# A change to a kernel

A Trainium2 kernel in Tile. Each change is traced through the code before it is run; then its result is given, and at the end why.

## The inputs

From the reference program:

~~~python
D_MODEL = 1024
BATCH = 1
SEQ = 1024
DEPTH = 2
CHUNK = 64
N_MIXERS = 3
ALPHA = (2.0 * DEPTH) ** 0.25
BETA = (8.0 * DEPTH) ** -0.25
LN_EPS = 1e-5
RMS_EPS = 1e-6
SC_WIDTH = 3
MLA_HEADS = 8
QK_NOPE = 128
QK_ROPE = 64
V_HEAD = 128
Q_LORA = 3 * D_MODEL // 8
KV_LORA = D_MODEL // 4
ROPE_THETA = 10000.0
Q_BLOCK = 128
CONF_WIDTH = 31
D_FF = 4 * D_MODEL
N_A = len(range(0, DEPTH, N_MIXERS))
N_B = len(range(1, DEPTH, N_MIXERS))
N_C = len(range(2, DEPTH, N_MIXERS))
kernel_name = "hybrid_chunk_causal_deepnorm_trunk"
_drawn_inputs = setup_inputs
def setup_inputs(seed: int = 0) -> dict:
    key = jax.random.key(seed)
    ks = iter(jax.random.split(key, 40))
    D = D_MODEL
    gain = lambda shape: 1.0 + 0.02 * jax.random.normal(next(ks), shape, jnp.float32)
    bias = lambda shape: 0.02 * jax.random.normal(next(ks), shape, jnp.float32)
    return {
        "x": jax.random.normal(next(ks), (BATCH, SEQ, D), jnp.float32),
        "sc_w_in": _normal(next(ks), (N_A, D, 3 * D), D),
        "sc_conv_w": _normal(next(ks), (N_A, SC_WIDTH, D), SC_WIDTH),
        "sc_w_out": _normal(next(ks), (N_A, D, D), D, BETA),
        "mla_w_dq": _normal(next(ks), (N_B, D, Q_LORA), D),
        "mla_g_q": gain((N_B, Q_LORA)),
        "mla_w_uq": _normal(next(ks), (N_B, Q_LORA, MLA_HEADS * (QK_NOPE + QK_ROPE)), Q_LORA),
        "mla_w_dkv": _normal(next(ks), (N_B, D, KV_LORA + QK_ROPE), D),
        "mla_g_kv": gain((N_B, KV_LORA)),
        "mla_w_uk": _normal(next(ks), (N_B, KV_LORA, MLA_HEADS, QK_NOPE), KV_LORA),
        "mla_w_uv": _normal(next(ks), (N_B, KV_LORA, MLA_HEADS, V_HEAD), KV_LORA, BETA),
        "mla_w_o": _normal(next(ks), (N_B, MLA_HEADS * V_HEAD, D), MLA_HEADS * V_HEAD, BETA),
        "cf_w_pw1": _normal(next(ks), (N_C, D, 2 * D), D),
        "cf_b_pw1": bias((N_C, 2 * D)),
        "cf_dw_w": _normal(next(ks), (N_C, CONF_WIDTH, D), CONF_WIDTH),
        "cf_dw_b": bias((N_C, D)),
        "cf_norm_g": gain((N_C, D)),
        "cf_norm_b": bias((N_C, D)),
        "cf_w_pw2": _normal(next(ks), (N_C, D, D), D, BETA),
        "cf_b_pw2": bias((N_C, D)),
        "ff_w1": _normal(next(ks), (DEPTH, D, D_FF), D, BETA),
        "ff_w2": _normal(next(ks), (DEPTH, D_FF, D), D_FF, BETA),
        "ln_mix_g": gain((DEPTH, D)),
        "ln_mix_b": bias((DEPTH, D)),
        "ln_ff_g": gain((DEPTH, D)),
        "ln_ff_b": bias((DEPTH, D)),
    }
def setup_inputs(seed=0):
    import zlib
    import numpy as np
    out = dict(_drawn_inputs(seed))
    spreads = {}
    factors = {'mla_w_dq': 3.478,
     'mla_g_q': 8.0,
     'mla_w_uq': 3.49,
     'mla_w_dkv': 2.8,
     'mla_g_kv': 8.0,
     'mla_w_uk': 3.812}
    for name, (base, spread) in spreads.items():
        noise = np.random.default_rng([zlib.crc32(name.encode()), seed]).standard_normal(out[name].shape)
        drawn = base * np.exp(spread * noise) if base else spread * noise
        out[name] = __import__('jax').numpy.asarray(drawn.astype(out[name].dtype))
    for name, factor in factors.items():
        out[name] = (out[name] * factor).astype(out[name].dtype)
    return out
~~~

## The kernel

This version passes the check below.

~~~python
import concourse.bass as bass
import concourse.tile as tile
from concourse import mybir
from concourse.masks import make_identity
from concourse._compat import with_exitstack
F32 = mybir.dt.float32
F32R = mybir.dt.float32r
AF = mybir.ActivationFunctionType
ALU = mybir.AluOpType
AX = mybir.AxisListType
P = 128
T = 1024
D = 1024
NT = T // P
NK = D // P
HB = 512
HEADS = 8
DEPTH = 2
ALPHA = (2.0 * DEPTH) ** 0.25
LN_EPS = 1e-5
RMS_EPS = 1e-6
Q_LORA = 384
KV_LORA = 256
DFF = 4096
NF = DFF // P
SCALE = (128 + 64) ** -0.5
NEG = -3.0e38
GV_LN = 0
GV_CONV = 48
GV_GQ = 72
GV_GKV = 75
GV_N = 77
@with_exitstack
def trunk_kernel(ctx, tc, x, xT, w_sci, w_sco, w_lat, w_qk, w_rv, w_o, w_f1, w_f2, gvec, grow, rope, out):
    nc = tc.nc
    sb = ctx.enter_context(tc.tile_pool(name="sb", bufs=1))
    banks = []
    nb = [8]
    def psum(name):
        return tc.tile_pool(name=name, bufs=1, space=bass.MemoryType.PSUM, reuse_waits="tile")
    dr = ctx.enter_context(tc.tile_pool(name="dr", bufs=1, space=bass.MemoryType.DRAM))
    work = []
    def stage_pool(name):
        pool = tc.tile_pool(name=name, bufs=1, reuse_waits="tile")
        work.append(pool.__enter__())
        return pool
    NACT = 34
    def act1(dtype=F32R):
        return sb.tile([P, 2 * HB], dtype, tag="act", bufs=NACT, name="act")
    def act():
        t = act1()
        return t[:, 0:HB], t[:, HB:2 * HB]
    def tmp(w=T):
        return work[-1].tile([P, w], F32, tag="tmp", bufs=4, name="tmp")
    def row(w=HB):
        return work[-1].tile([P, w], F32, tag="row", bufs=4, name="row")
    def stat(w=8):
        return sb.tile([P, w], F32, tag="stat", bufs=10, name="stat")
    def xrt():
        return act1(F32)
    def psA():
        return banks[-1].tile([P, T], F32, tag="pA", bufs=2, name="pA")
    def psB():
        return banks[-1].tile([P, HB], F32, tag="pB", bufs=nb[0], name="pB")
    def split(src, hi, lo):
        nc.scalar.copy(hi, src)
        nc.vector.tensor_tensor(lo, src, hi.bitcast(F32), op=ALU.subtract)
    def wpair():
        t = work[-1].tile([P, 2 * T], F32R, tag="w", bufs=5, name="w")
        return t[:, 0:T], t[:, T:2 * T]
    def hbt():
        return work[-1].tile([P, HB], F32, tag="half", bufs=19, name="half")
    def fpair():
        t = work[-1].tile([P, 2 * HB], F32R, tag="fp", bufs=8, name="fp")
        return t[:, 0:HB], t[:, HB:2 * HB]
    def piece(src, w=T):
        wh, wl = wpair()
        for a in range(0, w, HB):
            b = min(w, a + HB)
            raw = work[-1].tile([P, HB], F32, tag="raw", bufs=2, name="raw")
            nc.sync.dma_start(raw[:, 0:b - a], src[:, a:b])
            split(raw[:, 0:b - a], wh[:, a:b], wl[:, a:b])
        return wh, wl
    def mm3(ps, lhs, rhs, first, last, go_on=False):
        (lh, ll), (rh, rl) = lhs, rhs
        nc.tensor.matmul(ps, lh, rh, start=first, stop=False, skip_group_check=go_on)
        nc.tensor.matmul(ps, lh, rl, start=False, stop=False, skip_group_check=go_on)
        nc.tensor.matmul(ps, ll, rh, start=False, stop=last, skip_group_check=go_on)
    def cols(pr, a, b):
        return pr[0][:, a:b], pr[1][:, a:b]
    ident = sb.tile([P, P], F32, name="ident")
    make_identity(nc, ident)
    ones = sb.tile([P, 1], F32, name="ones")
    nc.vector.memset(ones, 1.0)
    gv = sb.tile([P, GV_N], F32, name="gv")
    nc.gpsimd.dma_start(gv, gvec)
    eps = sb.tile([P, 1], F32, name="eps")
    nc.vector.memset(eps, LN_EPS)
    warm = stat()
    nc.scalar.activation(warm[:, 0:1], eps, AF.Sqrt)
    def proj(ps, wp, k0, nk, rhs):
        for k in range(nk):
            mm3(ps, cols(wp, k0 + k * P, k0 + (k + 1) * P), rhs[k], k == 0, k == nk - 1)
    def token_out(t, lhs, wps, xr, first):
        n = len(lhs)
        c = slice((t % 4) * P, (t % 4 + 1) * P)
        for d in range(2):
            s = slice(d * HB, (d + 1) * HB)
            ps = psB()
            for i in range(n):
                lh, ll = lhs[i]
                mm3(ps, (lh[:, c], ll[:, c]), cols(wps[i], d * HB, (d + 1) * HB), i == 0, i == n - 1)
            if first:
                nc.vector.scalar_tensor_tensor(xr[:, s], xr[:, s], ALPHA, ps, op0=ALU.mult, op1=ALU.add)
            else:
                nc.vector.tensor_tensor(xr[:, s], xr[:, s], ps, op=ALU.add)
    def newton(r, v, t):
        nc.vector.tensor_tensor(t, r, r, op=ALU.mult)
        nc.vector.tensor_tensor(t, t, v, op=ALU.mult)
        nc.vector.tensor_scalar(t, t, -0.5, 1.5, op0=ALU.mult, op1=ALU.add)
        nc.vector.tensor_tensor(r, r, t, op=ALU.mult)
    def ln_half(xr, s, d):
        st = s[:, 0:12].rearrange("p (a b) -> p a b", a=2)
        nc.vector.bn_stats(st[:, d], xr[:, d * HB:(d + 1) * HB])
    def ln_stats(xr, s=None, d=0):
        cols = (0, 1) if s is None else (d,)
        s = stat(24) if s is None else s
        st = s[:, 0:12].rearrange("p (a b) -> p a b", a=2)
        for d in cols:
            nc.vector.bn_stats(st[:, d], xr[:, d * HB:(d + 1) * HB])
        mv = s[:, 12:14]
        nc.vector.bn_aggr(mv, st)
        var, r, t = mv[:, 1:2], s[:, 14:15], s[:, 15:16]
        nc.scalar.activation(t, var, AF.Sqrt, bias=eps)
        nc.vector.reciprocal(r, t)
        nc.vector.tensor_scalar(t, var, LN_EPS, r, op0=ALU.add, op1=ALU.mult)
        nc.vector.tensor_scalar(t, t, r, -0.5, op0=ALU.mult, op1=ALU.mult)
        nc.vector.tensor_scalar(r, t, 1.5, r, op0=ALU.add, op1=ALU.mult)
        return mv[:, 0:1], r, s
    def ln_z(xr, s=None, d=0):
        mu, r, _ = ln_stats(xr, s, d)
        nc.vector.tensor_scalar(xr, xr, mu, r, op0=ALU.subtract, op1=ALU.mult)
    def ln_T(l, half, k, xrs, y, cut):
        ps = psB()
        for j in range(4):
            nc.tensor.transpose(ps[:, j * P:(j + 1) * P], xrs[half * 4 + j][:, k * P:(k + 1) * P], ident)
        nc.scalar.activation(y, ps, AF.Identity, scale=gv[:, l * 16 + k:l * 16 + k + 1],
                             bias=gv[:, l * 16 + 8 + k:l * 16 + 9 + k])
        if not cut:
            return None
        h, lo = act()
        split(y, h, lo)
        return h, lo
    def ln_rows(l, new=row):
        gr = []
        for i in range(2):
            for d in range(2):
                r = new()
                nc.gpsimd.dma_start(r, grow[2 * l + i:2 * l + i + 1, d * HB:(d + 1) * HB].broadcast_to([P, HB]))
                gr.append(r)
        return gr
    def ln_affine(xr, gr, engs):
        for d in range(2):
            s = slice(d * HB, (d + 1) * HB)
            engs[d].tensor_tensor(xr[:, s], xr[:, s], gr[d], op=ALU.mult)
            engs[d].tensor_tensor(xr[:, s], xr[:, s], gr[2 + d], op=ALU.add)
    class Stage:
        def __init__(self, keep):
            self.xt = [[None] * NK, [None] * NK]
            self.keep = keep
            self.y = [None] * NK
            self.todo = []
        def pump(self, n):
            for _ in range(min(n, len(self.todo))):
                self.todo.pop(0)()
        def add_T(self, l, half, xrs, order=range(NK)):
            def mk(k):
                def f():
                    if self.keep:
                        if self.y[k] is None:
                            self.y[k] = act1(F32)
                        y = self.y[k][:, half * HB:(half + 1) * HB]
                    else:
                        y = act1(F32)[:, 0:HB]
                    self.xt[half][k] = ln_T(l, half, k, xrs, y, not (self.keep and half and k < 4))
                return f
            self.todo += [mk(k) for k in order]
    def last_chunk(l, lhs_of, wps, xrs, first, zs):
        st = Stage(True)
        for t in range(NT):
            token_out(t, lhs_of(t), wps, xrs[t], first)
            ln_z(xrs[t])
            nc.gpsimd.dma_start(zs[t * P:(t + 1) * P], xrs[t])
            if t == 3:
                st.add_T(l, 0, xrs)
            if t > 3:
                st.pump(4)
        st.add_T(l, 1, xrs, (4, 0, 5, 1, 6, 2, 7, 3))
        return st
    NPAIR = NF // 2
    LEAD = 4
    def weight_sums(r, s1):
        (a11, a12), (a21, a22) = [(a[:, 0:HB], a[:, HB:T]) for a in r]
        nc.gpsimd.tensor_tensor(s1, a21, a22, op=ALU.add)
        nc.gpsimd.tensor_tensor(a21, a11, a21, op=ALU.subtract)
        nc.gpsimd.tensor_tensor(a11, s1, a11, op=ALU.subtract)
        nc.gpsimd.tensor_tensor(a12, a12, a11, op=ALU.subtract)
    def lead_sums(l, p, ws, after=None):
        r = [act1(F32), act1(F32)]
        s1 = hbt() if after is None else act1(F32)[:, 0:HB]
        for i in range(2):
            if after is not None:
                nc.vector.tensor_copy(r[i][:, 0:1], after)
            nc.gpsimd.dma_start(r[i], w_f1[l, p + NPAIR * i])
        weight_sums(r, s1)
        nc.gpsimd.dma_start(ws[:, 0:T], r[0])
        nc.gpsimd.dma_start(ws[:, T:T + HB], r[1][:, 0:HB])
        nc.gpsimd.dma_start(ws[:, T + HB:2 * T], s1)
    AHEAD = 6
    AHEAD2 = 4
    def ffn(l, lnl, st, zs, xa, hs, ws, out_l, finish, early=None):
        xc = {1: st.xt[0][0:4], 2: st.xt[0][4:8]}
        raw = {}
        s1w = {}
        held = {}
        def load(p):
            raw[p] = [act1(F32) for _ in range(1 if p < LEAD else 2)]
            for i, r in enumerate(raw[p]):
                nc.sync.dma_start(r, w_f1[l, p + NPAIR * i])
        def sums(p):
            s1w[p] = hbt()
            weight_sums(raw[p], s1w[p])
        def fetch(p, k):
            if k == 3:
                raw[p] = [act1(F32), None]
                nc.sync.dma_start(raw[p][0], ws[p][:, 0:T])
            else:
                raw[p][1] = act1(F32)
                nc.sync.dma_start(raw[p][1][:, 0:HB], ws[p][:, T:T + HB])
                nc.sync.dma_start(raw[p][1][:, HB:T], w_f1[l, p + NPAIR, :, HB:T])
                s1w[p] = hbt()
                nc.sync.dma_start(s1w[p], ws[p][:, T + HB:2 * T])
        def operand(p, k):
            src = s1w[p] if k == 5 else raw[p][k in (4, 7)]
            if k != 5:
                src = src[:, 0:HB] if k in (1, 6, 7) else src[:, HB:T]
            wh, wl = fpair()
            split(src, wh, wl)
            return wh, wl
        seq = [(p, k) for p in range(LEAD) for k in (1, 2)] + [(p, 3) for p in range(LEAD)]
        seq += [(p, k) for p in range(LEAD) for k in (6, 7, 5, 4)]
        seq += [(p, k) for p in range(LEAD, NPAIR) for k in (1, 2, 6, 7, 5, 3, 4)]
        ready = {}
        def ahead(n):
            while seq and len(ready) < n:
                p, k = seq.pop(0)
                if p not in raw:
                    load(p)
                if p < LEAD and k in (3, 6):
                    fetch(p, k)
                elif k == 6:
                    sums(p)
                ready[p, k] = operand(p, k)
            if not seq:
                ahead2(AHEAD - len(ready))
        chores = []
        def chore(k):
            while len(xc.get(k, ())) < 4:
                chores.pop(0)()
        def product(p, k):
            ahead(AHEAD)
            chore(k)
            wp = ready.pop((p, k))
            ps = psB()
            for j in range(4):
                mm3(ps, cols(wp, j * P, (j + 1) * P), xc[k][j], j == 0, j == 3)
            return ps
        def add(o, a, b, op=ALU.add):
            nc.vector.tensor_tensor(o, a, b, op=op)
        def begin(p):
            s1 = hbt()
            nc.scalar.copy(s1, product(p, 1))
            c11 = hbt()
            add(c11, s1, product(p, 2))
            held[p] = [s1, c11, None]
        def rest(p):
            s1, c11, c12 = held.pop(p)
            ps = product(p, 6)
            if c12 is None:
                u2 = s1
                add(u2, s1, ps)
                u3 = hbt()
                add(u3, u2, product(p, 7))
                ps = product(p, 5)
                add(u2, u2, ps)
                c22 = hbt()
                add(c22, u3, ps)
                add(u2, u2, product(p, 3))
                c12 = u2
            else:
                add(c12, c12, ps)
                u3 = s1
                add(u3, s1, ps)
                add(u3, u3, product(p, 7))
                ps = product(p, 5)
                add(c12, c12, ps)
                c22 = hbt()
                add(c22, u3, ps)
            c21 = u3
            add(c21, u3, product(p, 4), ALU.subtract)
            a11, a21, a12, a22 = c11, c12, c21, c22
            for a in (a11, a21, a22, a12):
                nc.scalar.activation(a, a, AF.Relu)
                nc.scalar.activation(a, a, AF.Square)
            s1 = hbt()
            add(s1, a21, a22)
            s2 = hbt()
            add(s2, s1, a11, ALU.subtract)
            s3 = a21
            add(s3, a11, a21, ALU.subtract)
            s4 = hbt()
            add(s4, a12, s2, ALU.subtract)
            for k, a in ((1, a11), (4, a22), (5, s1), (6, s2), (7, s3), (2, a12), (3, s4)):
                (nc.sync if p < NPAIR - 1 else nc.gpsimd).dma_start(hs[k, p], a)
        def block(k, j):
            return {11: st.y[j][:, 0:HB], 12: st.y[j][:, HB:T],
                    21: st.y[j + 4][:, 0:HB], 22: st.y[j + 4][:, HB:T]}[k]
        def combine(j):
            add(block(12, j), block(22, j), block(12, j), ALU.subtract)
            add(block(11, j), block(12, j), block(11, j))
        def cut(k, b, j):
            h, lo = act()
            split(block(b, j), h, lo)
            xc.setdefault(k, []).append((h, lo))
        def diff(k, b, j):
            a = (22, 11) if k == 5 else (11, 21)
            add(block(b, j), block(a[0], j), block(a[1], j), ALU.subtract)
            cut(k, b, j)
        chores += [lambda j=j: combine(j) for j in range(4)]
        chores += [lambda j=j: cut(6, 11, j) for j in range(4)] + [lambda j=j: cut(7, 12, j) for j in range(4)]
        chores += [lambda j=j: diff(5, 22, j) for j in range(4)] + [lambda j=j: diff(4, 21, j) for j in range(4)]
        for p in range(LEAD):
            load(p)
        for p, n in enumerate((4, 4, 0, 0)):
            begin(p)
            st.pump(n)
            if p:
                for _ in range(2 if p < 3 else 4):
                    chores.pop(0)()
        st.pump(len(st.todo))
        xc[3] = st.xt[1][4:8]
        for p in range(LEAD):
            held[p][2] = hbt()
            add(held[p][2], held[p][0], product(p, 3))
            for _ in range(2):
                chores.pop(0)()
        order2 = (1, 2, 5, 6, 3, 7, 4)
        seq2 = [(k, p) for k in order2 for p in range(NPAIR)]
        ready2 = {}
        ta, tb = {}, {}
        def part(d, p):
            if p // 2 not in d:
                d[p // 2] = act1(F32)
            return d[p // 2][:, (p % 2) * HB:(p % 2 + 1) * HB]
        lring, nleft = [], [0]
        def left(k, p, js):
            if not lring:
                lring.extend(hbt() for _ in range(6))
            n = len(js) * P
            th, tl = fpair()
            hr = lring[nleft[0] % len(lring)][:, 0:n]
            nleft[0] += 1
            nc.sync.dma_start(hr, hs[k, p][:, js[0] * P:js[0] * P + n])
            split(hr, th[:, 0:n], tl[:, 0:n])
            return th, tl
        def second(k, p):
            def block2(r, c):
                return w_f2[l, p + NPAIR * r, :, c * HB:(c + 1) * HB]
            hh = hl = None
            if k != 4:
                hr = hbt()
                nc.sync.dma_start(hr, hs[k, p])
                hh, hl = act()
                split(hr, hh, hl)
            w = hbt() if k == 2 else part(tb if k in (3, 7) else ta, p)
            if k in (1, 2, 3):
                nc.sync.dma_start(w, block2(*{1: (0, 0), 2: (1, 0), 3: (1, 1)}[k]))
            wp = act() if k == 4 else fpair()
            split(w, *wp)
            if k in (2, 5, 6, 3):
                v = hbt()
                nc.sync.dma_start(v, block2(*{2: (0, 1), 5: (1, 1), 6: (1, 0), 3: (0, 1)}[k]))
                t = part(tb if k == 3 else ta, p)
                nc.vector.tensor_tensor(t, *((t, v) if k == 3 else (v, t)), op=ALU.subtract)
            return hh, hl, wp
        def ahead2(n):
            while seq2 and len(ready2) < n:
                ready2[seq2[0]] = second(*seq2[0])
                seq2.pop(0)
        xrs = []
        gr = []
        def affine(t):
            if not gr:
                gr.extend(ln_rows(lnl, hbt))
            xr = xrt()
            nc.sync.dma_start(xr, zs[t * P:(t + 1) * P])
            ln_affine(xr, gr, (nc.gpsimd, nc.gpsimd))
            nc.sync.dma_start(xa[t * P:(t + 1) * P], xr)
        def residual(t):
            xr = xrt()
            nc.sync.dma_start(xr, xa[t * P:(t + 1) * P])
            xrs.append(xr)
        for p in range(NPAIR):
            if p >= LEAD:
                begin(p)
            if 5 <= p < 5 + NT:
                affine(p - 5)
            rest(p)
        st2 = Stage(False)
        quad = {1: (0, 0), 2: (0, 0), 5: (1, 1), 6: (0, 1), 3: (0, 1), 7: (1, 1), 4: (1, 0)}
        early_s = {}
        def done(k, j, ps):
            i, d = quad[k]
            o = xrs[4 * i + j][:, d * HB:(d + 1) * HB]
            if k in (1, 5, 6, 4):
                nc.vector.scalar_tensor_tensor(o, o, ALPHA, ps, op0=ALU.mult, op1=ALU.add)
            else:
                nc.vector.tensor_tensor(o, o, ps, op=ALU.add)
        def half_stats(t, d):
            early_s[t] = stat(24)
            ln_half(xrs[t], early_s[t], d)
        post = []
        X = Y = None
        for k in order2[:-1]:
            if k == 1:
                X = [psB() for _ in range(4)]
            elif k in (2, 5):
                Y = [psB() for _ in range(4)]
            pss = X if k in (1, 6, 7) else Y
            for p in range(NPAIR):
                ahead2(AHEAD2)
                hh, hl, wp = ready2.pop((k, p))
                for j in range(4):
                    c = slice(j * P, (j + 1) * P)
                    mm3(pss[j], (hh[:, c], hl[:, c]), wp, p == 0 and k in (1, 2, 5), p == NPAIR - 1,
                        k in (6, 3, 7))
                if k == 1 and 4 <= p < 4 + NT:
                    residual(p - 4)
                if k == 5 and p < 4:
                    half_stats(p, 0)
                if k == 7 and p % (2 if out_l else 4) == 1 and post:
                    post.pop(0)()
                elif k == 7:
                    st2.pump(1)
            ahead2(AHEAD2)
            for j in range(4):
                done(k, j, pss[j])
            if k == 3:
                Y = pss = None
                post += [lambda j=j: finish(j, xrs, early_s[j], 1) for j in range(4)]
                if out_l is not None:
                    post.append(lambda: st2.add_T(out_l, 0, xrs))
        passes = ((0, 1), (2,), (3,))
        todo = [(js, p) for js in passes for p in range(NPAIR)]
        lefts, wps = {}, {}
        for js in passes:
            for p in range(NPAIR):
                if js == passes[0]:
                    ahead2(AHEAD2)
                    wps[p] = ready2.pop((4, p))[2]
                while todo and len(lefts) < (3 if len(wps) < 8 else 7):
                    lefts[todo[0]] = left(4, todo[0][1], todo[0][0])
                    todo.pop(0)
                hh, hl = lefts.pop((js, p))
                for i, j in enumerate(js):
                    c = slice(i * P, (i + 1) * P)
                    mm3(X[j], (hh[:, c], hl[:, c]), wps[p], False, p == NPAIR - 1, True)
                if p % 4 == 1:
                    st2.pump(1)
                if p == 9:
                    for j in js:
                        half_stats(4 + j, 1)
                if early and js == passes[-1] and p in (10, 12, 14):
                    early()
            for j in js:
                done(4, j, X[j])
                finish(4 + j, xrs, early_s[4 + j], 0)
        if out_l is not None:
            st2.add_T(out_l, 1, xrs)
        return st2, xrs
    scope = psum("p0")
    banks.append(scope.__enter__())
    stage = stage_pool("s0")
    xa = dr.tile([T, D], F32, name="xa")
    zs = [dr.tile([T, D], F32, name="z%d" % i) for i in range(2)]
    hs = {(k, p): dr.tile([P, HB], F32, name="h%d_%d" % (k, p)) for k in range(1, 8) for p in range(NPAIR)}
    wss = [[dr.tile([P, 2 * T], F32, name="ws%d_%d" % (l, p)) for p in range(LEAD)] for l in range(DEPTH)]
    yd = {(c, h): dr.tile([P, HB], F32, name="yd%d_%d" % (c, h)) for c in range(NK) for h in range(2)}
    tiles = [m + c for c in range(4) for m in (8, 16, 0)]
    NU = len(tiles)
    xraw = [None] * NK
    xc = {(g, h): [] for g in range(2) for h in range(2)}
    raw, s1w, held, ready = {}, {}, {}, {}
    yt = {}
    def load_x(k, half):
        if xraw[k] is None:
            xraw[k] = act1(F32)
        nc.scalar.dma_start(xraw[k][:, half * HB:(half + 1) * HB], xT[k * P:(k + 1) * P, half * HB:(half + 1) * HB])
    def split_x(k, half):
        h, lo = act()
        split(xraw[k][:, half * HB:(half + 1) * HB], h, lo)
        xc[k // 4, half].append((h, lo))
    def load_w(u, i, a=0, b=T):
        r = raw.setdefault(u, [None, None])
        if r[i] is None:
            r[i] = act1(F32)
        nc.sync.dma_start(r[i][:, a:b], w_sci[tiles[u] + 4 * i][:, a:b])
    first = {(u, i): [fpair(), fpair()] for u, i in ((0, 0), (0, 1), (1, 0), (1, 1))}
    def first_k(k, ps):
        for (u, i), q in ps:
            mm3(q, cols(first[u, i][k // 4], (k % 4) * P, (k % 4 + 1) * P), xc[k // 4, 0][k % 4],
                k == 0, k == NK - 1)
    def first_w(q):
        sl = slice((q % 2) * 256, (q % 2) * 256 + 256)
        for u, i in first:
            wh, wl = first[u, i][q // 2]
            split(raw[u][i][:, q * 256:q * 256 + 256], wh[:, sl], wl[:, sl])
    for q in range(4):
        load_x(2 * q, 0)
        for u, i in first:
            load_w(u, i, q * 256, q * 256 + 256)
        load_x(2 * q + 1, 0)
        split_x(2 * q, 0)
        first_w(q)
        split_x(2 * q + 1, 0)
    for k in range(NK):
        load_x(k, 1)
    def begin(u, a, b):
        s1, c11 = hbt(), hbt()
        nc.scalar.copy(s1, a)
        nc.vector.tensor_tensor(c11, s1, b(), op=ALU.add)
        held[u] = [s1, c11, None]
    quad = {0: [None] * 4, 1: [None] * 4}
    def take(u, q, ps):
        quad[u][q] = hbt()
        nc.scalar.copy(quad[u][q], ps)
    def add(o, a, b, op=ALU.add):
        nc.vector.tensor_tensor(o, a, b, op=op)
    rows = {}
    def conv(c, q):
        ch = c + 4 * (q // 2)
        w = lambda i: gv[:, GV_CONV + 8 * i + ch:GV_CONV + 8 * i + ch + 1]
        v = quad[3 * c + 1][q]
        add(v, quad[3 * c][q], v, ALU.mult)
        y = hbt()
        nc.scalar.activation(y, v, AF.Identity, scale=w(2))
        stt = lambda o, a, k: nc.vector.scalar_tensor_tensor(o, a, w(k), o, op0=ALU.mult, op1=ALU.add)
        stt(y[:, 1:HB], v[:, 0:HB - 1], 1)
        stt(y[:, 2:HB], v[:, 0:HB - 2], 0)
        if q % 2:
            before = quad[3 * c + 1][q - 1]
            stt(y[:, 0:2], before[:, HB - 2:HB], 0)
            stt(y[:, 0:1], before[:, HB - 1:HB], 1)
        rows[c, q] = y
        quad[3 * c][q] = None
        if len([1 for i in range(4) if (c, i) in rows]) == 4:
            quad.pop(3 * c)
            quad.pop(3 * c + 1)
    def gates(u):
        c, i = divmod(u, 3)
        if i == 1:
            for q in range(4):
                conv(c, q)
        elif i == 2:
            b = quad.pop(u)
            for q in range(4):
                ch, half = c + 4 * (q // 2), q % 2
                y = rows.pop((c, q))
                add(y, y, b[q], ALU.mult)
                if c < 3:
                    nc.sync.dma_start(yd[ch, half], y)
                else:
                    yt[ch, half] = act()
                    split(y, *yt[ch, half])
    left_half = [(a, psB()) for a in first]
    for k in range(NK):
        first_k(k, left_half)
    for (u, i), ps in left_half:
        take(u, 2 * i, ps)
    for k in range(NK):
        split_x(k, 1)
    for q in (0, 2):
        conv(0, q)
    for u, i in first:
        ps = psB()
        for k in range(NK):
            mm3(ps, cols(first[u, i][k // 4], (k % 4) * P, (k % 4 + 1) * P), xc[k // 4, 1][k % 4], k == 0, k == NK - 1)
        take(u, 2 * i + 1, ps)
    left_half = None
    ps = None
    first.clear()
    raw.pop(0)
    raw.pop(1)
    xc[1], xc[2], xc[3] = xc[0, 0], xc[1, 0], xc[1, 1]
    xc.pop((0, 1))
    SLEAD = 3
    seq = [(u, k) for u in range(2, SLEAD + 1) for k in (1, 2)] + [(u, 3) for u in range(2, SLEAD + 1)]
    seq += [(u, k) for u in range(2, SLEAD + 1) for k in (6, 7, 5, 4)]
    seq += [(u, k) for u in range(SLEAD + 1, NU) for k in (1, 2, 6, 7, 5, 3, 4)]
    extra = []
    def operand(u, k):
        if u not in raw:
            load_w(u, 0)
        if raw[u][1] is None and k not in (1, 2):
            load_w(u, 1)
        if k == (3 if u <= SLEAD else 6):
            s1w[u] = hbt()
            weight_sums(raw[u], s1w[u])
        src = s1w[u] if k == 5 else raw[u][k in (4, 7)]
        if k != 5:
            src = src[:, 0:HB] if k in (1, 6, 7) else src[:, HB:T]
        wh, wl = fpair()
        split(src, wh, wl)
        return wh, wl
    def ahead(n):
        while seq and len(ready) < n:
            ready[seq[0]] = operand(*seq[0])
            seq.pop(0)
        if not seq:
            for _ in range(2):
                if extra:
                    extra.pop(0)()
    chores = []
    def product(u, k):
        ahead(AHEAD)
        while len(xc.get(k, ())) < 4:
            chores.pop(0)()
        wp = ready.pop((u, k))
        ps = psB()
        for j in range(4):
            mm3(ps, cols(wp, j * P, (j + 1) * P), xc[k][j], j == 0, j == 3)
        return ps
    def xblock(k, j):
        return {11: xraw[j][:, 0:HB], 12: xraw[j][:, HB:T], 21: xraw[j + 4][:, 0:HB], 22: xraw[j + 4][:, HB:T]}[k]
    def combine(j):
        add(xblock(12, j), xblock(22, j), xblock(12, j), ALU.subtract)
        add(xblock(11, j), xblock(12, j), xblock(11, j))
    def cut(k, b, j):
        h, lo = act()
        split(xblock(b, j), h, lo)
        xc.setdefault(k, []).append((h, lo))
    def diff(k, b, j):
        a = (22, 11) if k == 5 else (11, 21)
        add(xblock(b, j), xblock(a[0], j), xblock(a[1], j), ALU.subtract)
        cut(k, b, j)
    chores += [lambda j=j: combine(j) for j in range(4)]
    chores += [lambda j=j: cut(6, 11, j) for j in range(4)] + [lambda j=j: cut(7, 12, j) for j in range(4)]
    chores += [lambda j=j: diff(5, 22, j) for j in range(4)] + [lambda j=j: diff(4, 21, j) for j in range(4)]
    def rest(u):
        s1, c11, c12 = held.pop(u)
        ps = product(u, 6)
        if c12 is None:
            u2 = s1
            add(u2, s1, ps)
            u3 = hbt()
            add(u3, u2, product(u, 7))
            ps = product(u, 5)
            add(u2, u2, ps)
            c22 = hbt()
            add(c22, u3, ps)
            add(u2, u2, product(u, 3))
            c12 = u2
        else:
            add(c12, c12, ps)
            u3 = s1
            add(u3, s1, ps)
            add(u3, u3, product(u, 7))
            ps = product(u, 5)
            add(c12, c12, ps)
            c22 = hbt()
            add(c22, u3, ps)
        c21 = u3
        add(c21, u3, product(u, 4), ALU.subtract)
        quad[u] = [c11, c12, c21, c22]
    for u in range(2, SLEAD + 1):
        begin(u, product(u, 1), lambda: product(u, 2))
        for _ in range(4):
            chores.pop(0)()
    for u in range(2, SLEAD + 1):
        held[u][2] = hbt()
        add(held[u][2], held[u][0], product(u, 3))
        for _ in range(2):
            chores.pop(0)()
    def weight(i, new):
        wh, wl = new(), new()
        for a in (0, HB):
            r = hbt()
            nc.sync.dma_start(r, w_sco[i, :, a:a + HB])
            split(r, wh[:, a:a + HB], wl[:, a:a + HB])
        return wh, wl
    def fp1():
        return work[-1].tile([P, 2 * HB], F32R, tag="fp", bufs=8, name="fp")
    def get_y(c, half):
        r = hbt()
        nc.sync.dma_start(r, yd[c, half])
        yt[c, half] = act()
        split(r, *yt[c, half])
    one, two = (0, 4, 1, 5), (2, 6, 3, 7)
    wso = {}
    for c in one:
        extra.append(lambda c=c: wso.setdefault(c, weight(c, act1)))
        extra.append(lambda c=c: get_y(c, 0))
    done_sums = []
    for u in range(2, NU):
        if u in (6, 7, 9, 10):
            lead_sums(0, len(done_sums), wss[0][len(done_sums)])
            done_sums.append(u)
        if u > SLEAD:
            begin(u, product(u, 1), lambda: product(u, 2))
        rest(u)
        if u == 2:
            conv(0, 1)
            conv(0, 3)
        gates(u)
    while extra:
        extra.pop(0)()
    xrs = [xrt() for _ in range(NT)]
    for t in range(NT):
        nc.gpsimd.dma_start(xrs[t], x[t * P:(t + 1) * P])
    for t in range(NT):
        if t < 4:
            get_y(one[t], 1)
        else:
            c = two[t - 4]
            wso[c] = weight(c, fp1)
            if c % 4 < 3:
                get_y(c, 0)
                get_y(c, 1)
        token_out(t, [yt[c, t // 4] for c in one], [wso[c] for c in one], xrs[t], True)
    st = last_chunk(0, lambda t: [yt[c, t // 4] for c in two], [wso[c] for c in two], xrs, False, zs[0])
    stage.__exit__(None, None, None)
    stage = stage_pool("s1")
    spill = dr.tile([T, D], F32, name="spill")
    def keep_z(t, xrs, s, d):
        ln_z(xrs[t], s, d)
        nc.gpsimd.dma_start(spill[t * P:(t + 1) * P], xrs[t])
    lw = []
    def early_lat():
        wh, wl = act1(), act1()
        for a in (0, HB):
            raw = work[-1].tile([P, HB], F32, tag="half", bufs=19, name="half")
            nc.scalar.dma_start(raw, w_lat[len(lw), :, a:a + HB])
            split(raw, wh[:, a:a + HB], wl[:, a:a + HB])
        lw.append((wh, wl))
    st, xrs = ffn(0, 0, st, zs[0], xa, hs, wss[0], 1, keep_z, early_lat)
    stage.__exit__(None, None, None)
    stage = stage_pool("s2")
    XT = st.xt
    lat = {}
    acc = {}
    def latent(i, half, wp):
        ps = psB()
        proj(ps, wp, 0, NK, XT[half])
        if i == 5:
            return ps
        hs = slice(half * HB, (half + 1) * HB)
        if half == 0:
            lat[i] = act1(F32)
            if i in (0, 3):
                acc[i // 3] = act1(F32)
        lat[i, half] = lat[i][:, hs]
        nc.scalar.copy(lat[i, half], ps)
        a = acc[i // 3][:, hs]
        if i in (0, 3):
            nc.scalar.activation(a, ps, AF.Square)
        else:
            sq = tmp(HB)
            nc.scalar.activation(sq, ps, AF.Square)
            nc.vector.tensor_tensor(a, a, sq, op=ALU.add)
    def rms_rstd(g, half, n):
        ps = psB()
        for j in range(4):
            c = half * HB + j * P
            nc.tensor.matmul(ps[:, j:j + 1], acc[g][:, c:c + P], ones, start=True, stop=True)
        s = stat(24)
        v, r, t = s[:, 0:4], s[:, 4:8], s[:, 8:12]
        nc.vector.tensor_scalar(v, ps[:, 0:4], 1.0 / n, RMS_EPS, op0=ALU.mult, op1=ALU.add)
        nc.scalar.activation(t, v, AF.Sqrt)
        nc.vector.reciprocal(r, t)
        newton(r, v, t)
        return r
    def rms_scale(rs, half, ids, gcol):
        r = psB()
        for j in range(4):
            nc.tensor.matmul(r[:, j * P:(j + 1) * P], rs[:, j:j + 1].broadcast_to([P, P]), ident,
                             start=True, stop=True)
        o = []
        for j, i in enumerate(ids):
            y = tmp(HB)
            nc.vector.scalar_tensor_tensor(y, lat[i, half], gv[:, gcol + j:gcol + j + 1], r,
                                           op0=ALU.mult, op1=ALU.mult)
            h, lo = act()
            split(y, h, lo)
            o.append((h, lo))
        return o
    for i in range(3):
        latent(i, 0, lw[i])
        st.pump(4)
    for i in range(3):
        latent(i, 1, lw[i])
        lead_sums(1, i, wss[1][i], lat[i, 1][:, 0:1])
    ropes = []
    for i in range(2):
        for half in range(2):
            r = row()
            nc.gpsimd.dma_start(r, rope[i, :, half * HB:(half + 1) * HB])
            ropes.append(r)
    def rotate(ps, half):
        ab = tmp()
        a, b = ab[:, 0:HB], ab[:, HB:T]
        for j in range(4):
            k = j ^ 1
            nc.scalar.copy(b[j * 32:(j + 1) * 32], ps[k * 32:(k + 1) * 32])
        nc.vector.tensor_tensor(a, ropes[half], ps, op=ALU.mult)
        nc.vector.tensor_tensor(b, b, ropes[2 + half], op=ALU.mult)
        nc.vector.tensor_tensor(a, a, b, op=ALU.add)
        return a
    lw = [piece(w_lat[i]) for i in range(3, 6)]
    kpe = []
    latent(3, 0, lw[0])
    lead_sums(1, 3, wss[1][3], lat[3, 0][:, 0:1])
    rs = [rms_rstd(0, half, Q_LORA) for half in range(2)]
    latent(3, 1, lw[0])
    cq = [rms_scale(rs[half], half, (0, 1, 2), GV_GQ) for half in range(2)]
    for half in range(2):
        latent(4, half, lw[1])
    for half in range(2):
        ps = latent(5, half, lw[2])
        if half == 0:
            rs = [rms_rstd(1, i, KV_LORA) for i in range(2)]
        h, lo = act()
        split(rotate(ps, half), h, lo)
        kpe.append((h, lo))
    ckv = [rms_scale(rs[half], half, (3, 4), GV_GKV) for half in range(2)]
    hw = {}
    qn, kn, qp, vv = {}, {}, {}, {}
    def evac(ps):
        h, lo = act()
        split(ps, h, lo)
        return h, lo
    def load_qk(h):
        hw["qk", h] = piece(w_qk[h], 640)
    def load_rv(j):
        hw["rv", j] = piece(w_rv[j], 896)
    def do_q(h, half):
        ps = psB()
        proj(ps, hw["qk", h], 0, 3, cq[half])
        qn[h, half] = evac(ps)
    def do_k(h, half):
        ps = psB()
        proj(ps, hw["qk", h], 384, 2, ckv[half])
        kn[h, half] = evac(ps)
    def do_rope(j, half):
        ps = psB()
        proj(ps, hw["rv", j], 0, 3, cq[half])
        a = rotate(ps, half)
        for e in range(2):
            s, o = slice(64 * e, 64 * e + 64), slice(64 - 64 * e, 128 - 64 * e)
            if half == 0:
                qp[2 * j + e] = act1()
            t = qp[2 * j + e][:, half * HB:(half + 1) * HB]
            nc.scalar.copy(t[s], a[s])
            nc.vector.tensor_tensor(t[o], a[s], t[s].bitcast(F32), op=ALU.subtract)
            qp[2 * j + e, half] = t
    def do_v(j, i):
        ps = psB()
        for n in range(2):
            kb = 2 * i + n
            for k in range(2):
                ch, cl = ckv[kb // 4][k]
                c = slice((kb % 4) * P, (kb % 4 + 1) * P)
                mm3(ps[:, n * 256:(n + 1) * 256], (ch[:, c], cl[:, c]),
                    cols(hw["rv", j], 384 + 256 * k, 640 + 256 * k), k == 0, k == 1)
        vv[j, i] = evac(ps)
    def proj_units(h):
        u = [lambda: load_qk(h)]
        if h % 2 == 0:
            u.append(lambda: load_rv(h // 2))
        u += [lambda half=half: do_q(h, half) for half in range(2)]
        if h % 2 == 0:
            u += [lambda half=half: do_rope(h // 2, half) for half in range(2)]
        u += [lambda half=half: do_k(h, half) for half in range(2)]
        if h % 2 == 0:
            u += [lambda i=i: do_v(h // 2, i) for i in range(4)]
        return u
    def score(h, qb):
        L = (qb + 1) * P
        ps = psB() if L <= HB else psA()
        c = slice((qb % 4) * P, (qb % 4 + 1) * P)
        qh, ql = (a[:, c] for a in qn[h, qb // 4])
        qr = qp[h, qb // 4][:, c]
        for half in range(2):
            n = min(max(L - half * HB, 0), HB)
            if n == 0:
                continue
            n = max(n, 256)
            o = ps[:, half * HB:half * HB + n]
            kh, kl = (a[:, 0:n] for a in kn[h, half])
            rh, rl = (a[:, 0:n] for a in kpe[half])
            nc.tensor.matmul(o, qh, kh, start=True, stop=False)
            nc.tensor.matmul(o, qh, kl, start=False, stop=False)
            nc.tensor.matmul(o, ql, kh, start=False, stop=False)
            nc.tensor.matmul(o, qr, rh, start=False, stop=False)
            nc.tensor.matmul(o, qr, rl, start=False, stop=True)
        nc.vector.memset(ps[0:64, L - 64:L], NEG)
        s = stat()
        nc.vector.reduce_max(s[:, 0:1], ps[:, 0:L], axis=AX.X)
        nc.vector.tensor_scalar(s[:, 1:2], s[:, 0:1], -SCALE, None, op0=ALU.mult)
        p = tmp()
        nc.scalar.activation(p[:, 0:L], ps[:, 0:L], AF.Exp, bias=s[:, 1:2], scale=SCALE, accum_out=s[:, 2:3])
        nc.vector.reciprocal(s[:, 3:4], s[:, 2:3])
        nc.vector.tensor_scalar(p[:, 0:L], p[:, 0:L], s[:, 3:4], None, op0=ALU.mult)
        return p
    pt = {}
    def transp(h, qb, p):
        g = qb // 2
        o = (qb % 2) * P
        if (h, g) not in pt:
            pt[h, g] = []
            for _ in range((2 * g + 1) // 4 + 1):
                a, b = wpair()
                pt[h, g].append((a.rearrange("p (k q) -> p k q", k=4), b.rearrange("p (k q) -> p k q", k=4)))
            kb = 2 * g + 1
            for a in pt[h, g][kb // 4]:
                nc.vector.memset(a[:, kb % 4, 0:P].bitcast(F32), 0.0)
        for q4 in range(0, qb + 1, 4):
            n = min(4, qb + 1 - q4)
            ps = psB()
            for j in range(n):
                nc.tensor.transpose(ps[:, j * P:(j + 1) * P], p[:, (q4 + j) * P:(q4 + j + 1) * P], ident)
            a, b = pt[h, g][q4 // 4]
            src = ps[:, 0:n * P].rearrange("p (k q) -> p k q", k=n)
            split(src, a[:, 0:n, o:o + P], b[:, 0:n, o:o + P])
    oT = {}
    def pv(h, g):
        if h not in oT:
            oT[h] = xrt()
        ps = psB()
        n = 2 * g + 2
        e = (h % 2) * P
        for kb in range(n):
            vh, vl = vv[h // 2, kb // 2]
            c = slice((kb % 2) * 256 + e, (kb % 2) * 256 + e + P)
            a, b = pt[h, g][kb // 4]
            mm3(ps[:, 0:256], (vh[:, c], vl[:, c]), (a[:, kb % 4], b[:, kb % 4]), kb == 0, kb == n - 1)
        nc.scalar.copy(oT[h][:, g * 256:(g + 1) * 256], ps[:, 0:256])
    for f in proj_units(0):
        f()
    nxt = proj_units(1)
    for _ in range(3):
        nxt.pop(0)()
    scope.__exit__(None, None, None)
    scope = psum("p1")
    banks.append(scope.__enter__())
    nb[0] = 4
    units = [(h, qb) for h in range(HEADS) for qb in range(NT)]
    ot = {}
    wo = []
    xrs = []
    def split_o(h, half):
        ot[h, half] = evac(oT[h][:, half * HB:(half + 1) * HB])
    def attended(t):
        xrs.append(xrt())
        nc.gpsimd.dma_start(xrs[t], xa[t * P:(t + 1) * P])
        token_out(t, [ot[i, t // 4] for i in range(4)], wo, xrs[t], True)
    def out_units():
        u = []
        for h in range(4):
            u.append(lambda h=h: wo.append(piece(w_o[h])))
            u.append(lambda h=h: split_o(h, 0))
        u += [lambda t=t: attended(t) for t in range(2)]
        u += [lambda h=h: split_o(h, 1) for h in range(4)]
        u += [lambda t=t: attended(t) for t in range(2, 6)]
        u += [lambda half=half: split_o(4, half) for half in range(2)]
        u += [lambda: attended(6)]
        u += [lambda half=half: split_o(5, half) for half in range(2)]
        u += [lambda: attended(7)]
        return u
    ps_ = {}
    fill = []
    pend = []
    LAG = 2
    def turn(j):
        h, qb = units[j]
        transp(h, qb, ps_.pop(j))
        if qb % 2 == 1:
            pend.append((h, qb // 2))
    zrow = []
    def rows_ahead(i):
        d, t = divmod(i, NT)
        c = slice(d * HB, (d + 1) * HB)
        if t == 0:
            zrow[:] = [act1(F32)]
            for j in range(2):
                nc.gpsimd.dma_start(zrow[0][:, j * HB:(j + 1) * HB], grow[2 + j:3 + j, c].broadcast_to([P, HB]))
        z = act1(F32)[:, 0:HB]
        nc.gpsimd.dma_start(z, spill[t * P:(t + 1) * P, c])
        nc.gpsimd.tensor_tensor(z, z, zrow[0][:, 0:HB], op=ALU.mult)
        nc.gpsimd.tensor_tensor(z, z, zrow[0][:, HB:T], op=ALU.add)
        nc.gpsimd.dma_start(xa[t * P:(t + 1) * P, c], z)
    for i, (h, qb) in enumerate(units):
        if 4 <= i < 36 and i % 2 == 0:
            rows_ahead((i - 4) // 2)
        if qb == 0:
            while fill:
                fill.pop(0)()
            fill = nxt if h == 0 else proj_units(h + 1) if h + 1 < HEADS else out_units()
        ps_[i] = score(h, qb)
        for _ in range(3):
            if fill:
                fill.pop(0)()
        while pend:
            pv(*pend.pop(0))
        if i >= LAG:
            turn(i - LAG)
    for j in range(len(units) - LAG, len(units)):
        turn(j)
        while pend:
            pv(*pend.pop(0))
    while fill:
        fill.pop(0)()
    scope.__exit__(None, None, None)
    scope = psum("p2")
    banks.append(scope.__enter__())
    nb[0] = 8
    wo = [piece(w_o[4 + i]) for i in range(2)]
    for half in range(2):
        for h in range(6, 8):
            split_o(h, half)
    wo += [piece(w_o[6 + i]) for i in range(2)]
    st = last_chunk(2, lambda t: [ot[4 + i, t // 4] for i in range(4)], wo, xrs, False, zs[1])
    stage.__exit__(None, None, None)
    stage = stage_pool("s3")
    ogr = []
    def emit(t, xrs, s, d):
        if not ogr:
            ogr.extend(ln_rows(3, hbt))
        gr = ogr
        xr = xrs[t]
        mu, r, s = ln_stats(xr, s, d)
        nc.vector.tensor_scalar(s[:, 17:18], mu, r, -1.0, op0=ALU.mult, op1=ALU.mult)
        for d in range(2):
            c = slice(d * HB, (d + 1) * HB)
            if t == NT - 1:
                nc.vector.scalar_tensor_tensor(xr[:, c], xr[:, c], mu, gr[d], op0=ALU.subtract, op1=ALU.mult)
                nc.vector.scalar_tensor_tensor(xr[:, c], xr[:, c], r, gr[2 + d], op0=ALU.mult, op1=ALU.add)
            else:
                nc.scalar.activation(xr[:, c], xr[:, c], AF.Identity, scale=r, bias=s[:, 17:18])
                last = t >= NT // 2
                (nc.gpsimd if d and not last else nc.vector).tensor_tensor(xr[:, c], xr[:, c], gr[d], op=ALU.mult)
                (nc.vector if last else nc.gpsimd).tensor_tensor(xr[:, c], xr[:, c], gr[2 + d], op=ALU.add)
            (nc.sync if t == NT - 1 and d else nc.scalar if t == NT - 1 else nc.gpsimd).dma_start(
                out[t * P:(t + 1) * P, c], xr[:, c])
    ffn(1, 2, st, zs[1], xa, hs, wss[1], None, emit)
    stage.__exit__(None, None, None)
    scope.__exit__(None, None, None)
def layout(inputs):
    import numpy as np
    c = np.ascontiguousarray
    g = {k: np.asarray(v) for k, v in inputs.items()}
    f = np.float32
    def ktile(w):
        kk, m = w.shape
        return c(w.reshape(kk // P, P, m).transpose(1, 0, 2).reshape(P, kk // P * m))
    def mtile(w):
        kk, m = w.shape
        return c(w.reshape(kk // P, P, m // P, P).transpose(2, 1, 0, 3).reshape(m // P, P, kk))
    x = g["x"][0]
    dkv = g["mla_w_dkv"][0]
    kpe = dkv[:, KV_LORA:]
    lat = np.concatenate([g["mla_w_dq"][0], dkv[:, :KV_LORA], kpe, kpe], 1)
    uq = g["mla_w_uq"][0].reshape(Q_LORA, HEADS, 192)
    uk, uv = g["mla_w_uk"][0], g["mla_w_uv"][0]
    w_qk = np.stack([np.concatenate([ktile(uq[:, h, :P]), ktile(uk[:, h])], 1) for h in range(HEADS)])
    w_rv = np.stack([np.concatenate([ktile(uq[:, 2 * j:2 * j + 2, P:].reshape(Q_LORA, P)),
                                     ktile(uv[:, 2 * j:2 * j + 2].reshape(KV_LORA, 2 * P))], 1)
                     for j in range(HEADS // 2)])
    lns = [g["ln_mix_g"][0], g["ln_mix_b"][0], g["ln_ff_g"][0], g["ln_ff_b"][0],
           g["ln_mix_g"][1], g["ln_mix_b"][1], g["ln_ff_g"][1], g["ln_ff_b"][1]]
    col = lambda v: v.reshape(-1, P).T
    gvec = np.concatenate([col(v) for v in lns[:6]] + [col(g["sc_conv_w"][0][i]) for i in range(3)]
                          + [col(g["mla_g_q"][0]), col(g["mla_g_kv"][0])], 1)
    inv = (10000.0 ** (-np.arange(0, 64, 2, dtype=np.float64) / 64)).astype(f)
    ang = (np.arange(T, dtype=f)[:, None] * inv[None, :]).astype(np.float64)
    cos, sin = np.cos(ang).astype(f).T, np.sin(ang).astype(f).T
    rope = np.stack([np.concatenate([cos] * 4), np.concatenate([-sin, sin, -sin, sin])])
    return {
        "in_x": c(x), "in_xT": c(x.T), "in_w_sci": mtile(g["sc_w_in"][0]),
        "in_w_sco": c(g["sc_w_out"][0].reshape(NK, P, D)), "in_w_lat": mtile(lat),
        "in_w_qk": c(w_qk), "in_w_rv": c(w_rv), "in_w_o": c(g["mla_w_o"][0].reshape(NK, P, D)),
        "in_w_f1": np.stack([mtile(w) for w in g["ff_w1"]]), "in_w_f2": c(g["ff_w2"].reshape(DEPTH, NF, P, D)),
        "in_gvec": c(gvec), "in_grow": np.stack(lns), "in_rope": c(rope),
    }
def kernel(**inputs):
    import numpy as np
    import concourse.bacc as bacc
    from concourse.bass_utils import run_bass_kernel_spmd
    nc = bacc.Bacc("TRN2", target_bir_lowering=False, num_devices=1)
    arrays = layout(inputs)
    args = [nc.dram_tensor(n, a.shape, mybir.dt.from_np(a.dtype), kind="ExternalInput").ap()
            for n, a in arrays.items()]
    args.append(nc.dram_tensor("out_0", (T, D), F32, kind="ExternalOutput").ap())
    with tile.TileContext(nc) as tc:
        trunk_kernel(tc, *args)
    r = run_bass_kernel_spmd(nc, [arrays], core_ids=[0])
    return r.results[0]["out_0"].reshape(1, T, D)
~~~

## The check

Each version is built for the chip and then run in the instruction-level simulator with its race detector on. The run must end, and the outputs must be finite and agree with the reference within bounds. A version can fail by a data race, a semaphore race, a deadlock, NaN or inf, wrong values, a read of memory that it has not written, or a refusal by the build. The simulator fills memory that was never written with NaN and refuses most reads of bytes that still belong to an earlier tile. Tile gives a tile its slot at its first write; tiles of one tag take their slots in the order in which the code first writes them, while other ready work may be reordered; a deadlock over slots is found when the kernel is built. The race detector takes semaphore waits and drains, with what follows from them, as order. Queue order serves between TensorE's matmuls and transposes, except in the row-tile case below; on another engine it does not order a compute instruction's write after an earlier compute instruction's read, whatever the distance. It also counts as data races, when nothing orders them, two engines on one PSUM bank and 32-partition quadrant, reads included; two matmuls from different row tiles of one tiling mode into one bank and quadrant; and two Pool instructions in which different Q7 cores both read or both write the same 16 partitions, the cores being counted from each operand's start partition. A wait on an engine's compute instruction covers its earlier compute instructions. Most reads of SBUF or PSUM bytes last written under another tensor's name are refused, padding included.

## Change 1, to the kernel above

~~~diff
--- before.py
+++ after.py
@@ -1019,10 +1019,12 @@
         for _ in range(3):
             if fill:
                 fill.pop(0)()
-        while pend:
-            pv(*pend.pop(0))
-        if i >= LAG:
-            turn(i - LAG)
+        if i % 2:
+            while pend:
+                pv(*pend.pop(0))
+            for j in (i - 1 - LAG, i - LAG):
+                if j >= 0:
+                    turn(j)
     for j in range(len(units) - LAG, len(units)):
         turn(j)
         while pend:
~~~

### Trace

1. There is one hunk, in the attention loop. The per-iteration `pv` drain and `turn(i - LAG)` become a block under `if i % 2:`, which drains `pend` and then turns units `i-3` and `i-2`. It touches tags `tmp` (4 slots), `w` (5), `pB` (4, from `nb[0] = 4`) and `act`, plus `pt`, `ps_` and `pend`. No shape, operand or engine changes.

2. Index bookkeeping. At i=1, j is -2 and -1, so nothing is turned. At i=3 units 0 and 1 are turned, at i=5 units 2 and 3, and at i=63 units 60 and 61. The tail turns 62 and 63 and drains after each. Every unit is turned exactly once, and each `pv(h, g)` comes after both of its turns. At the tail, `pend` holds (7,2) and is drained after `turn(62)`. Nothing is lost or doubled.

3. Does `tmp` fit? At odd i, before the turns, p of i-3 through i are live, which fills all 4 slots. A fifth user in the fill would be `rotate`. For odd h below 7 the fill is `proj_units(h+1)`, 12 units at 3 per trip: `load_qk`, `load_rv`, `do_q`; then `do_q`, `do_rope`, `do_rope` at qb=1, where i=8h+1 is odd. So `ab = tmp()` waits for p(i-3), which is read by `turn(i-3)` later in the code.

4. Can that turn run first? The two rope banks are held, leaving two `pB` slots for `pv(h-1,2)` and the transposes. `w` holds g2 (2), qk and rv, so one slot is free, and `pv` releases two more. Neither that `pv` nor the turns take an `act` tile, since `oT[h-1]` already exists. The ready transposes can go ahead of `rotate`, so this wait resolves.

5. Head 7, the `w` tag. The fill is `out_units()`: index 0 piece0, 1 split, 2 piece1 (i=56); 3 split, 4 piece2, 5 split (i=57); 6 piece3, 7 split, 8 `attended(0)` (i=58); 9 `attended(1)`, 10 and 11 splits (i=59). At i=55 the turns of 52 and 53 made pt(6,2), 2 slots. At i=56 wo0 and wo1 bring the count to 4, and at i=57 wo2 makes 5. Then `pv(6,2)` frees two, and `turn(54)` takes both for pt(6,3), since `(2 * g + 1) // 4 + 1` is 2 at g=3. All five are again held: wo0, wo1, wo2 and the pt(6,3) pair.

6. At i=58, `wo.append(piece(w_o[h]))` for h=3 needs a sixth slot. The `wo` tiles are read until `attended(7)`, and the older qk and rv tiles are finished. The only release that can come is pt(6,3), by `pv(6,3)`. The old loop issued that at the end of i=58; now i=58 is even and it moves to i=59, after that trip's fill.

7. Head 7, the `pB` tag. `attended(0)` calls `token_out` with four lhs; each of its two `ps = psB()` accumulates i=0..3, and i=3 reads wo3. Both banks stay held until wo3 arrives. `score(59)` has L=512, so it uses one psB and gives it back after its Exp, its p being the fourth `tmp` tile. `attended(1)` then takes two more psB, also needing wo3. That is 4 of 4 banks waiting on wo3.

8. Next in `pB` order is the `ps = psB()` of `pv(6,3)`, the fifth. First writes of a tag follow code order, so it cannot overtake the two of `attended(1)`. The cycle: `pv(6,3)` needs a bank; the banks need wo3; wo3 needs a `w` slot; that slot needs `pv(6,3)`. Could reordering open it? The two tag orders are fixed, and no other `w` tile can be released.

9. Cross-check with the old order: at i=58, `attended(0)` held two banks and `pv(6,3)` was the third of four, so wo3 got its slot. That agrees with the passing version.

10. Remaining places. The rope fill of step 3 is tight but opens. Operands stay the same, and dependencies are still tracked by tile, so no race or wrong value appears.

11. Weighing: the slot cycle at i=58 and 59 holds on every schedule that keeps first-write order, and it would be met while the kernel is being built. No other fault competes. The forecast is a deadlock over `w` and `pB` slots.

Verdict before the run: it deadlocks (chance of passing: 4 in 100).

### Result

The version deadlocked.

~~~text
DeadlockException: Deadlock detected!
Tile pA_12523 (needed by I-12524, InstMatmult from kernel.py::910) is waiting for a slot of tag 'pA' (without tag= or offset=, a tile's tag is its name) of pool 'p1' (bufs=2); all of that tag's slots are held by pA_12334, pA_12389.
Tile raw_12756 (needed by I-12757, InstDMACopy from kernel.py::81) is waiting for a slot of tag 'raw' (without tag= or offset=, a tile's tag is its name) of pool 's2' (bufs=2); all of that tag's slots are held by raw_12205, raw_12209.
Tile w_12204 (needed by I-12207, InstTensorCopy from kernel.py::66) is waiting for a slot of tag 'w' (without tag= or offset=, a tile's tag is its name) of pool 's2' (bufs=5); all of that tag's slots are held by w_12089, w_12101, w_12127, w_12159, w_12160.
Tile tmp_12349 (needed by I-12350, InstActivation from kernel.py::920) is waiting for a slot of tag 'tmp' (without tag= or offset=, a tile's tag is its name) of pool 's2' (bufs=4); all of that tag's slots are held by tmp_12085, tmp_12120, tmp_12200, tmp_12256.
Tile pB_12296 (needed by I-12297, InstMatmult from kernel.py::86) is waiting for a slot of tag 'pB' (without tag= or offset=, a tile's tag is its name) of pool 'p1' (bufs=4); all of that tag's slots are held by pB_12218, pB_12232, pB_12262, pB_12276.
If the tiles on a line above must be live at the same time, raise bufs= for their tag or give some of them another tag.
  line 1115, in kernel: with tile.TileContext(nc) as tc:
~~~

## Trying a fix

Steps 6 to 8 found this cycle. `w_12204` is wo3, behind three `wo` tiles and the pt(6,3) pair `w_12159`, `w_12160`; `pB_12296` is the bank of `pv(6,3)`, behind the four of `attended(0)` and `attended(1)`. The repair has to issue `pv(6,3)` before `attended(1)`, leaving the turns paired.

~~~diff
--- before.py
+++ after.py
@@ -1020,7 +1020,7 @@
             if fill:
                 fill.pop(0)()
+        while pend:
+            pv(*pend.pop(0))
         if i % 2:
-            while pend:
-                pv(*pend.pop(0))
             for j in (i - 1 - LAG, i - LAG):
                 if j >= 0:
~~~

Odd units are turned on the trip of the passing loop, so every `pv` in the loop returns to its old trip. At i=58 `pv(6,3)` takes the third bank after two of `attended(0)`, freeing the slot for wo3. pt(7,0) and pt(7,1) each need one slot; pt(7,2) comes after `attended(7)`. The remaining risk is `rotate` at qb=1: four `tmp` tiles are live, but two banks stay free for `turn(i-3)`. Chance of passing: 90 in 100.

The patched version passed the check.

The pass confirms that draining `pend` on every trip removes the slot cycle while the turns stay paired under `if i % 2:`. The patch cures the fault without adding order; it gives up only the change's grouping of `pv` with the paired turns. It does not prove the change's own placement of `pv` safe elsewhere, and the patched version was not run on a chip. The code shows no second place to mend.

## Why change 1 failed

The deciding rule is that tiles of one tag are first written in code order, so a `pv` whose completion frees a slot cannot overtake earlier bank users that wait for that slot. It comes from Tile's slot allocation. Before the change, the drain on every trip protected these lines: unit 55, turned at i=57, had its `pv` at the end of i=58, ahead of `attended(1)`.

On a chip. The build stops while the instructions are being ordered, so no program exists and nothing reaches a chip.

The trace in hindsight. Steps 5 to 8 decided it, and they hold. Recounted: units 52 and 53 turn at i=55, 54 and 55 at i=57; piece 3 is fill index 6, at i=58; `attended(1)` is index 9, at i=59. The `rotate` wait of steps 3 and 4 does open in the patched version, which keeps the paired turns and was built to the end. Step 10's freedom from races and wrong values was never tested on change 1 itself, whose build stopped; the patched version passed both tests.

To carry over. When a consumer that frees slots is moved later in a loop, list for each tag the tiles first written between its old and new place, and check whether those, together with tiles still held from before, fill every slot of a tag that the consumer needs while waiting for what the consumer frees, in that tag or another. Here two of the four banks were those of `attended(0)`, first written before the old place of `pv(6,3)`.
